# A change to a kernel

A Trainium2 kernel in raw Bass. Each change is traced through the code before it is run; then its result is given, and at the end why.

## The inputs

From the reference program:

~~~python
D_MODEL = 1024
BATCH = 1
SEQ = 512
DEPTH = 2
HEAD_DIM = 64
MLA_HEADS = 8
MLA_NOPE = 64
MLA_ROPE = 32
MLA_V = 64
MLA_Q_LORA = 384
MLA_KV_LORA = 256
ROPE_THETA = 10000.0
SWA_HEADS = 8
SWA_KV_HEADS = 2
SWA_WINDOW = 128
REL_BUCKETS = 32
REL_MAX_DIST = 128
FOX_HEADS = 16
D_FF = 4 * D_MODEL
D_PLE = 256
BLOCK_Q = 128
DN_ALPHA = (2 * DEPTH) ** 0.25
DN_BETA = (8 * DEPTH) ** -0.25
NORM_EPS = 1e-5
NEG_INF = -1e30
N_EVEN = (DEPTH + 1) // 2
N_ODD = DEPTH // 2
EVEN_SPLIT = (MLA_Q_LORA, MLA_KV_LORA, MLA_ROPE, SWA_HEADS * HEAD_DIM,
              SWA_KV_HEADS * HEAD_DIM, SWA_KV_HEADS * HEAD_DIM)
EVEN_IN = MLA_Q_LORA + MLA_KV_LORA + MLA_ROPE + (SWA_HEADS + 2 * SWA_KV_HEADS) * HEAD_DIM
EVEN_MIX = MLA_HEADS * MLA_V + SWA_HEADS * HEAD_DIM
ODD_SPLIT = (FOX_HEADS * HEAD_DIM, FOX_HEADS * HEAD_DIM, FOX_HEADS * HEAD_DIM, FOX_HEADS)
ODD_IN = 3 * FOX_HEADS * HEAD_DIM + FOX_HEADS
ODD_MIX = FOX_HEADS * HEAD_DIM
DEPTH_2 = 1
GLA_HEADS = 4
GLA_DK = 64
def setup_inputs(seed=0):
    out = dict(first_inputs(seed))
    for name, value in second_inputs(seed + 1).items():
        if name != "x":
            out[name + "_2"] = value
    return out
def setup_inputs(seed=0):
    import zlib
    import numpy as np
    out = dict(_drawn_inputs(seed))
    spreads = {}
    factors = {'ev_q_norm': 8.0,
     'ev_kv_norm': 8.0,
     'ev_sinks': 32.602,
     'ple_b_gate': 7.487,
     'b_gate_2': 8.0,
     'gla_norm_g_2': 7.882,
     'norm2_g_2': 4.797,
     'norm_f_g_2': 22.575,
     'rel_bias': 3.003}
    for name, (base, spread) in spreads.items():
        noise = np.random.default_rng([zlib.crc32(name.encode()), seed]).standard_normal(out[name].shape)
        drawn = base * np.exp(spread * noise) if base else spread * noise
        out[name] = __import__('jax').numpy.asarray(drawn.astype(out[name].dtype))
    for name, factor in factors.items():
        out[name] = (out[name] * factor).astype(out[name].dtype)
    return out
~~~

## The kernel

This version passes the check below. Parts that the changes do not touch are left out, as marked.

~~~python
from contextlib import ExitStack
import numpy as np
import concourse.bass as bass
from concourse import mybir
F32 = mybir.dt.float32
F32R = mybir.dt.float32r
ALU = mybir.AluOpType
ACT = mybir.ActivationFunctionType
P = 128
S = 512
T = S // P
D = 1024
KD = D // P
UNIT = 512
CHUNK = 2 * UNIT
RAW = 4
WS = 2
# ... lines 18 to 29 left out
PLE_K = 2
# ... lines 31 to 38 left out
FIRST, CHUNKS = {}, 0
for _name, _n in STAGES:
    FIRST[_name] = CHUNKS
# ... lines 42 to 44 left out
CAUSAL_S = [(0, 0), (2, 0), (0, 128), (1, 0)]
WINDOW_S = [(0, 0), (0, 128), (1, 0), (1, 256)]
CAUSAL_ORDER = [(3, 1), (0, 3), (2, 3), (1, 4)]
# ... lines 48 to 54 stand in the diff
def kind_of(h):
    return "mla" if h < MLA_H else "swa" if h < FOX0 else "fox"
# ... lines 57 to 71 left out
        self.engine, self.sem, self.n, self.extra = engine, sem, 0, 0
# ... lines 73 to 95 left out
def program(nc, d, out, stop=None):
    ctx = ExitStack()
    with ctx:
        def sb(name, shape, dt=F32, at=ctx):
            return at.enter_context(nc.sbuf_tensor(name, shape, dt))
        def sem(name):
            return ctx.enter_context(nc.semaphore(name))
        X = sb("X", [P, T, D])
        XTH = sb("XTH", [P, KD, S], F32R)
        XTL = sb("XTL", [P, KD, S], F32R)
        RW = sb("RW", [P, RAW, CHUNK])
        WH = sb("WH", [P, WS, CHUNK], F32R)
        WL = sb("WL", [P, WS, CHUNK], F32R)
        IDENT = sb("IDENT", [P, P])
        MASKROW = sb("MASKROW", [P, S])
        CHUNKTRI = sb("CHUNKTRI", [P, P])
        IDENT_R = sb("IDENT_R", [P, P], F32R)
# ... lines 113 to 118 stand in the diff
        STD = sb("STD", [P, T])
        RSTD = sb("RSTD", [P, T])
        NMR = sb("NMR", [P, T])
        MN = sb("MN", [P, 4, T])
        SM = sb("SM", [P, 4, T])
        ES = sb("ES", [P, 4, T])
        NB = sb("NB", [P, 4, T])
        PS = ctx.enter_context(nc.psum_tensor("PS", [P, 8, S], F32))
        PSF = PS[:, :, :].rearrange("p b n -> p (b n)")
        TRI = MASKROW[:, S - P:S]
        prepare = ExitStack()
        XS = sb("XS", [P, KD, S], at=prepare)
# ... lines 131 to 157 left out
        first = ExitStack()
# ... lines 159 to 182 left out
        second.close()
        attend.close()
# ... lines 185 to 198 stand in the diff
        EL = sb("EL", [P, PLE_K, S], F32R, at=embed)
        embed.close()
# ... lines 201 to 249 left out
        lo_split = sem("lo_split")
        chunk_used = sem("chunk_used")
        const_landed = sem("const_landed")
        vec_landed = sem("vec_landed")
        gate_landed = sem("gate_landed")
        bias_out = sem("bias_out")
        bias_stored = sem("bias_stored")
# ... lines 257 to 263 stand in the diff
        lat_std = sem("latent_std")
        lat_normed = sem("latent_normed")
# ... lines 266 to 291 left out
        tile_done = sem("tile_done")
# ... lines 293 to 295 left out
        centred = sem("centred")
        y_ready = sem("y_ready")
        x_turned = sem("x_turned")
        gated = sem("gated")
# ... lines 300 to 305 stand in the diff
        gla_const = sem("gla_landed")
        gla_small = sem("gla_small")
# ... lines 308 to 317 left out
        block = ctx.enter_context(nc.Block())
        boundaries = 8 if stop is None else stop + 1
# ... lines 320 to 325 stand in the diff
            with engine.Fori(0, 3) as r:
                for h in range(FOX0 + 2, FOX0 + 6):
# ... lines 328 to 331 left out
        def _(sp):
            def load(i, j):
                if j >= RAW:
                    sp.wait_ge(lo_split, j - RAW + 1 + RAW * i)
                sp.dma_start(RW[:, j % RAW, :], d["stream"][RAW * i + j]).then_inc(landed[j % RAW], 16)
# ... lines 337 to 340 left out
            last = ends[boundaries] if boundaries < 8 else CHUNKS
            cut = FIRST["out1"] + RAW
            over_chunks(sp, RAW, min(cut, last), load)
            if boundaries > 3:
                def load_row(h, r):
                    if h == FOX0:
                        sp.wait_ge(rows_stored, 16)
                    if h >= FOX0 + 2:
                        sp.wait_ge(masked, 4 * (h - 1) + 16 * r)
                    src = d["gate_rows"][bass.ds(h - FOX0 + 4 * r, 1), :].to_broadcast([P, S])
                    sp.dma_start(BC[:, h % 2, :], src).then_inc(bc_landed[h % 2], 16)
                fox_heads(sp, load_row)
# ... lines 353 to 365 stand in the diff
        @block.gpsimd
        def _(pool):
            own = Order(pool, pool_own)
            def cut(i, j):
                pool.wait_ge(landed[j % RAW], 16 * (j // RAW + 1) + 16 * i)
                if j >= WS:
                    pool.wait_ge(chunk_used, j - WS + 1 + RAW * i)
                pool.sem_inc(hi_split, 1)
# ... lines 374 to 378 left out
            def stage(hi, lo, src, done):
                own(pool.tensor_scalar(hi, src, 1.0, 1.0, ALU.mult, ALU.mult))
                pool.tensor_tensor(lo, src, hi.bitcast(F32), ALU.subtract).then_inc(done, 1)
            def stage_looped(hi, lo, src, done):
# ... lines 383 to 385 left out
                pool.tensor_tensor(lo, src, hi.bitcast(F32), ALU.subtract).then_inc(done, 1)
# ... lines 387 to 452 left out
            last = [FIRST["up1"], FIRST["ple1"], FIRST["gla"], FIRST["ffn"], CHUNKS][boundaries - 4]
            over_chunks(pool, FIRST["out1"] + WS - 1, last, cut)
        @block.tensor
        def _(pe):
            def mm(o, a, b, start, stop):
                return pe.matmul(o, a, b, start=start, stop=stop)
            def mm3(o, ah, al, bh, bl, start, stop):
                mm(o, ah, bh, start, False)
                mm(o, ah, bl, False, False)
                return mm(o, al, bh, False, stop)
# ... lines 463 to 471 stand in the diff
                        w = slice(u + col, u + col + P)
                        x = mm3(PS[:, bank + m, :], WH[:, cc % WS, w], WL[:, cc % WS, w],
# ... lines 474 to 482 stand in the diff
                        ts = slice(t * P, (t + 1) * P)
                        w = slice(u, u + UNIT)
                        x = mm3(PS[:, bank + t, :], h[:, k, ts], l[:, k, ts],
# ... lines 486 to 508 stand in the diff
                if h:
                    pe.wait_ge(masked, 4 * h + 16 * r)
                a = 0 if kind == "mla" else HD * (h % 2)
                rows = slice(a, a + (96 if kind == "mla" else HD))
                for i, _ in block_order(kind):
                    k0 = max(0, i - 1) * P if kind == "swa" else 0
                    n = (i + 1) * P - k0
                    bank, col = (WINDOW_S if kind == "swa" else CAUSAL_S)[i]
# ... lines 517 to 523 left out
            def turn(h, r):
# ... lines 525 to 529 left out
                for i in range(T):
                    k0 = max(0, i - 1) if window else 0
# ... lines 532 to 536 left out
            def pv(h, r):
                window = kind_of(h) == "swa"
                s, v, bank = h % 2, h // 2 % 2, 6 + h % 2
# ... lines 540 to 556 left out
            def attend_step(h, r, last):
# ... lines 558 to 561 left out
                    pv(h - 1, r)
# ... lines 563 to 607 stand in the diff
                x = mm(PS[:, h, 0:3 * P], REL[:, h:h + 1].to_broadcast([BUCKETS + 1, P]), ONEHOT[:, :], True, True)
            x.then_inc(proj, 1)
            pe.wait_ge(bias_out, 1)
            input_ready(1)
# ... lines 612 to 614 left out
            for k in range(KD):
# ... lines 616 to 618 left out
                for t in range(T):
                    ts = slice(t * P, (t + 1) * P)
# ... lines 621 to 625 left out
                if k % 2:
                    x.then_inc(chunk_used, 1)
            pe.wait_ge(evac, 2)
            c = FIRST["ckv"]
            for k in range(KD):
# ... lines 631 to 633 left out
                for t in range(T):
                    ts = slice(t * P, (t + 1) * P)
# ... lines 636 to 649 left out
            for n in range(6):
                half, k = n // 3, n % 3
# ... lines 652 to 658 left out
                if n % 2:
                    x.then_inc(chunk_used, 1)
# ... lines 661 to 667 left out
            x.then_inc(chunk_used, 1)
# ... lines 669 to 675 left out
            def block_end(b, name_out, name_up, name_down, groups, g0, k_tiles, k0):
                outward(FIRST[name_out])
# ... lines 678 to 686 stand in the diff
            if boundaries <= 1:
                return
# ... lines 689 to 701 stand in the diff
                    ts = slice(t * P, (t + 1) * P)
# ... lines 703 to 709 stand in the diff
            features(chunk0 + 8, 0)
# ... lines 711 to 739 left out
            if boundaries <= 4:
                return
# ... lines 742 to 754 stand in the diff
                    ts = slice(t * P, (t + 1) * P)
# ... lines 756 to 762 stand in the diff
            x.then_inc(gla_small, 1)
            pe.wait_ge(gla_prep, 3)
            tokens(c + 4, 4)
# ... lines 766 to 822 left out
            outward(FIRST["out2"])
# ... lines 824 to 832 stand in the diff
            M, A, SUB, MAX, MIN = ALU.mult, ALU.add, ALU.subtract, ALU.max, ALU.min
            def spread(ap, n, at=1):
                shape = list(ap.shape)
                return ap.unsqueeze(at).to_broadcast(shape[:at] + [n] + shape[at:])
            ve.memset(EPS[:, 0:1], LN_EPS)
            ve.memset(EPS[:, 1:2], RMS_EPS)
            ve.wait_ge(const_landed, CONST_ALL)
# ... lines 840 to 842 left out
            ve.tensor_scalar(NSINK[:, :], SINK[:, :], -1.0, None, M).then_inc(consts_made, 1)
# ... lines 844 to 850 stand in the diff
            ve.tensor_scalar(QS[:, :, :], PS[:, 0:4, :], -HD ** -0.5, None, M).then_inc(evac, 1)
            ve.wait_ge(chunk_used, FIRST["ckv"])
# ... lines 853 to 857 left out
            ve.wait_ge(chunk_used, FIRST["uq"])
# ... lines 859 to 873 left out
            ve.tensor_tensor(CMV[:, :, 1], CMV[:, :, 0], CMV[:, :, 1], A).then_inc(lat_sq, 1)
# ... lines 875 to 906 left out
            def mask(h, r):
# ... lines 908 to 914 left out
                for i, in_bank in block_order(kind):
                    n = min(i + 1, 2) * P if kind == "swa" else (i + 1) * P
                    at = (WINDOW_AT if kind == "swa" else CAUSAL_AT)[i]
                    bank, col = (WINDOW_S if kind == "swa" else CAUSAL_S)[i]
# ... lines 919 to 949 left out
            def probs_lo(h, r):
                n = 896 if kind_of(h) == "swa" else 1280
                ve.wait_ge(pt_hi, h + 1 + 4 * r)
                ve.tensor_tensor(PTL[:, h % 2, 0:n], PSF[:, 3 * S:3 * S + n],
                                 PTH[:, h % 2, 0:n].bitcast(F32), SUB).then_inc(pt_lo, 1)
            def out_lo(h, r):
                rows, tile = slice(HD * (h % 2), HD * (h % 2 + 1)), out_tile(h)
                ve.wait_ge(o_hi, h + 1 + 4 * r)
                ve.tensor_tensor(XTL[rows, tile + 2 * r, :], PS[rows, 6 + h % 2, :],
                                 XTH[rows, tile + 2 * r, :].bitcast(F32), SUB).then_inc(o_lo, 1)
# ... lines 960 to 980 left out
            added = [0]
# ... lines 982 to 988 stand in the diff
                            ve.wait_ge(tile_done, 3 * added[0] + t + 1)
                        else:
                            ve.wait_ge(chunk_used, end)
                        a = ALPHA if layer else 1.0
                        own(ve.scalar_tensor_tensor(X[:, t, :], X[:, t, :], a,
                                                    PSF[:, D * t:D * (t + 1)], M, A))
                    for j in range(2):
                        x = ve.bn_stats(BNS[:, t, 6 * j:6 * j + 6], X[:, t, UNIT * j:UNIT * (j + 1)])
                    own(x)
                    x = ve.bn_aggr(MV[:, t, :], BNS[:, t, :])
                    if not layer:
                        own(x)
                        x = ve.scalar_tensor_tensor(MV[:, t, 1:2], MV[:, t, 0:1], MV[:, t, 0:1],
                                                    MV[:, t, 1:2], M, A)
                    x.then_inc(var_ready, 1)
                def scale(t):
                    ve.wait_ge(std_ready, 4 * n + t + 1)
                    x = ve.reciprocal(RSTD[:, t:t + 1], STD[:, t:t + 1])
                    if layer:
# ... lines 1008 to 1090 stand in the diff
            hidden(FIRST["up0"], 0)
            split_hidden(FIRST["down0"], 32)
            boundary(1, FIRST["ple0"])
            if boundaries <= 2:
# ... lines 1095 to 1101 left out
            ve.tensor_tensor(SWL[:, :, :], SWR[:, :, :], SWH[:, :, :].bitcast(F32), SUB).then_inc(gates_z, 1)
# ... lines 1103 to 1106 left out
            ve.scalar_tensor_tensor(LA[:, :], LZ[:, :], -1.0, LZ[:, :], M, MAX).then_inc(gates_z, 1)
            ve.wait_ge(gates_ln, 1)
            ve.scalar_tensor_tensor(LF[:, :], LZ[:, :], 0.0, LA[:, :], MIN, SUB).then_inc(gates_log, 1)
            c = FIRST["fox"]
            ve.wait_ge(chunk_used, c + 4)
            ve.tensor_scalar(QF[:, 0:4, :], PS[:, 0:4, :], -HD ** -0.5, None, M).then_inc(evac, 1)
            ve.wait_ge(chunk_used, c + 8)
            ve.tensor_scalar(QF[:, 4:8, :], PS[:, 4:8, :], -HD ** -0.5, None, M).then_inc(evac, 1)
# ... lines 1115 to 1273 left out
            ve.tensor_tensor(CV[:, :, :], CV[:, :, :], GG[:, :, :], M).then_inc(gla_ve, 1)
            ve.wait_ge(gla_act, 5)
            ve.tensor_tensor(XTL[:, 0:4, :], PS[:, 0:4, :], XTH[:, 0:4, :].bitcast(F32), SUB).then_inc(gla_ve, 1)
# ... lines 1277 to 1283 left out
        def _(act):
            own = Order(act, act_own)
            F = ACT
            def load(o, i, done):
                act.dma_start(o, i).then_inc(done, 16)
            load(ONEHOT[:, :], d["onehot"], const_landed)
            load(REL[:, :], d["rel"], const_landed)
            load(XS[:, :, :], d["xt"], const_landed)
            load(IDENT[:, :], d["ident"], const_landed)
            load(MASKROW[:, :], d["maskrow"], const_landed)
# ... lines 1294 to 1299 stand in the diff
            for j in range(4):
                w = slice(2 * j, 2 * j + 2)
                act.copy(XTH[:, w, :], XS[:, w, :]).then_inc(xt_hi, 1)
# ... lines 1303 to 1308 left out
            act.activation(CSTD[:, :], CMV[:, :, 1], F.Sqrt, bias=EPS[:, 0:1]).then_inc(lat_std, 1)
            for f in range(5):
                act.wait_ge(lat_turned, f + 1)
                act.activation(CTH[:, f, :], PS[:, f, :], F.Copy, scale=GAIN[:, f:f + 1]).then_inc(lat_hi, 1)
            def exps(h, r):
                kind, s = kind_of(h), h % prob_slots(h)
                at = (WINDOW_AT + [896]) if kind == "swa" else (CAUSAL_AT + [1280])
                bias = NB if kind == "fox" else MN
# ... lines 1317 to 1350 left out
            def vectors(b):
                n = BOUND[b][2]
                load(G[:, 0, :], d["gain_rows"][n:n + 1, :].to_broadcast([P, D]), vec_landed)
                if BOUND[b][1] == "layer":
                    load(G[:, 1, :], d["bias_vecs"][n:n + 1, :].to_broadcast([P, D]), vec_landed)
            def boundary(b):
                add, kind, n = BOUND[b]
                layer = kind == "layer"
                def deviation(t):
                    act.wait_ge(var_ready, 4 * n + t + 1)
                    act.activation(STD[:, t:t + 1], MV[:, t, 1:2], F.Sqrt,
                                   bias=EPS[:, 0 if layer else 1:1 if layer else 2]).then_inc(std_ready, 1)
                def centre(t):
                    act.wait_ge(scale_ready, 4 * n + t + 1)
# ... lines 1365 to 1398 stand in the diff
            if boundaries <= 1:
                return
            act.wait_ge(y_ready, 4)
            vectors(1)
            embedding_inputs(0, 32)
            boundary(1)
            if boundaries <= 2:
                return
            embedding(0)
# ... lines 1408 to 1414 stand in the diff
            act.wait_ge(gates_z, 2)
            own(act.activation(LA[:, :], LA[:, :], F.Exp, scale=-1.0))
            act.activation(LA[:, :], LA[:, :], F.Ln, bias=1.0).then_inc(gates_ln, 1)
# ... lines 1418 to 1433 left out
            act.wait_ge(y_ready, 16)
            vectors(4)
            embedding_inputs(1, 64)
# ... lines 1437 to 1450 stand in the diff
            load(GN[:, :], d["gla_gain"].to_broadcast([P, DV]), gla_const)
            act.wait_ge(gla_prep, 4)
            own(act.activation(GA[:, :, :], GA[:, :, :], F.Exp, scale=-1.0))
            act.activation(GA[:, :, :], GA[:, :, :], F.Ln, bias=1.0).then_inc(gla_act, 1)
# ... lines 1455 to 1459 left out
            act.activation(KK[:, :, :], KK[:, :, :], F.Exp).then_inc(gla_act, 1)
            act.wait_ge(evac, 16)
            act.activation(GG[:, :, :], GG[:, :, :], F.Silu).then_inc(gla_act, 1)
            act.wait_ge(gla_prep, 8)
            act.copy(XTH[:, 4:8, :], CV[:, :, :]).then_inc(conv_hi, 1)
            act.wait_ge(gla_prep, 9)
            act.activation(OSTD[:, :], OMV[:, :, 1], F.Sqrt, bias=EPS[:, 1:2]).then_inc(gla_act, 1)
# ... lines 1467 to 1478 stand in the diff
                act.wait_ge(chunk_used, FIRST["ffn"] + 4 * (g + 1) + 8 * r)
                act.activation(GT[:, :, :], PS[:, bank:bank + 2, :], F.Silu).then_inc(gated, 1)
            gate(0, 0, 0)
            with act.Fori(0, 5) as r:
# ... lines 1483 to 1492 left out
def stream_of(i):
# ... lines 1494 to 1508 left out
    def dense(layer):
        up, down = i["w_up"][layer], i["w_down"][layer]
        g, e = i["ple_w_gate"][layer], i["ple_w_proj"][layer]
        out = [by_group(up), by_row(down)]
        for half in range(2):
# ... lines 1514 to 1547 left out
def kernel(**inputs):
# ... lines 1549 to 1553 left out
    arrays = dict(shape_constants())
# ... lines 1555 to 1558 left out
    arrays["rel"] = np.concatenate([i["rel_bias"], np.full((1, SWA_H), -BIG, f)])
    arrays["sinks"] = i["ev_sinks"]
    arrays["gains"] = np.ascontiguousarray(
        np.concatenate([i["ev_q_norm"][0], i["ev_kv_norm"][0]]).reshape(5, P).T)
# ... lines 1563 to 1568 stand in the diff
    arrays["w_gate"] = tiled(i["w_in_2"][0][:, 1536:1552])
    arrays["w_gate_up"] = np.concatenate([i["w_gate_up_2"][0], i["b_gate_2"]])
    arrays["conv_w"] = np.ascontiguousarray(i["conv_w_2"][0].reshape(3, T, P).transpose(2, 1, 0))
# ... lines 1572 to 1579 left out
    d["gate_rows"] = nc.dram_tensor("gate_rows", (RANK, S), F32, kind="Internal").ap()
# ... lines 1581 to 1584 left out
~~~

## The check

Each version is built for the chip and then run in the instruction-level simulator with its race detector on. The run must end, and the outputs must be finite and agree with the reference within bounds. A version can fail by a data race, a semaphore race, a deadlock, NaN or inf, wrong values, a read of memory that it has not written, or a refusal by the build. The simulator fills memory that was never written with NaN and refuses most reads of bytes that still belong to an earlier tile.

## Change 1, to the kernel above

~~~diff
--- before.py
+++ after.py
@@ -48,7 +48,7 @@
 WINDOW_ORDER = [(0, 2), (1, 2), (2, 4), (3, 4)]
 CAUSAL_T = [0, 512, 1024, 896]
 WINDOW_T = [0, 256, 512, 768]
-CONST_ALL = 16 * 10
+CONST_ALL = 16 * 12
 E_FIRST = 7
 E_FOX = 13
 FOX0 = 16
@@ -113,6 +113,8 @@
         TRI_R = sb("TRI_R", [P, P], F32R)
         CHUNKTRI_R = sb("CHUNKTRI_R", [P, P], F32R)
         EPS = sb("EPS", [P, 2])
+        GAINS = sb("GAINS", [P, 7, KD])
+        BIASES = sb("BIASES", [P, 4, KD])
         ONE = sb("ONE", [P, 1])
         MV = sb("MV", [P, T, 2])
         BNS = sb("BNS", [P, T, 12])
@@ -185,14 +187,15 @@
         dense = ExitStack()
         G = sb("G", [P, 2, D], at=dense)
         BG = sb("BG", [P, D], at=dense)
-        Y = sb("Y", [P, 2, D], at=dense)
         HT = sb("HT", [P, HT_TILES, S], at=dense)
         HSH = sb("HSH", [P, 2, S], F32R, at=dense)
         HSL = sb("HSL", [P, 2, S], F32R, at=dense)
         GT = sb("GT", [P, 2, S], at=dense)
+        YN = HT[:, 16:24, :].rearrange("p (t k) n -> p t (k n)", t=T)
+        YT = HT[:, 24:32, :]
         dense.close()
         embed = ExitStack()
-        _keep = sb("KEEP_DENSE", [P, 5, D], at=embed)
+        _keep = sb("KEEP_DENSE", [P, 3, D], at=embed)
         SG = sb("SG", [P, T, S], at=embed)
         ER = sb("ER", [P, PLE_K, S], at=embed)
         EH = sb("EH", [P, PLE_K, S], F32R, at=embed)
@@ -257,7 +260,8 @@
         bias_landed = sem("bias_landed")
         consts_made = sem("consts_made")
         xt_hi = sem("xt_hi")
-        xt_lo = sem("xt_lo")
+        xt_ready = sem("xt_ready")
+        yt_ready = sem("yt_ready")
         proj = sem("projected")
         evac = sem("evacuated")
         lat_sq = sem("latent_squares")
@@ -300,6 +304,7 @@
         relued = sem("hidden_out")
         hs_ready = sem("hidden_ready")
         emb_ready = sem("emb_ready")
+        emb_tile = sem("emb_tile")
         emb_z = sem("emb_z")
         emb_sig = sem("emb_sig")
         emb_x = sem("emb_x")
@@ -320,6 +325,7 @@
         BOUND = [(True, "layer", 0), (True, "layer", 1), (False, None, None), (True, "layer", 2),
                  (True, "layer", 3), (False, "rms", 4), (True, "rms", 5), (True, "rms", 6)]
         NORMS = [b for b in range(8) if BOUND[b][1]]
+        Y_BASE = [0, 4, 8, 12, 16, 20, 20, 20]
         def fox_heads(engine, body):
             for h in (FOX0, FOX0 + 1):
                 body(h, 0)
@@ -353,13 +359,14 @@
                 over_chunks(sp, cut, last, load)
             if boundaries == 8:
                 for t in range(T):
-                    sp.wait_ge(y_ready, 28 + t + 1)
+                    sp.wait_ge(y_ready, Y_BASE[7] + t + 1)
                     sp.dma_start(out[:, t, :], X[:, t, :]).then_inc(out_stored, 16)
                 sp.wait_ge(out_stored, 16 * T)
             if stop is not None:
                 if boundaries in (2, 5):
                     sp.wait_ge(gate_landed, 32 if boundaries == 2 else 64)
-                sp.wait_ge(y_ready, 4 * boundaries)
+                sp.wait_ge(y_ready, Y_BASE[boundaries])
+                sp.wait_ge(xt_ready, KD * (boundaries + 1))
                 sp.wait_ge(centred, 4 * sum(b < boundaries for b in NORMS))
                 sp.dma_start(out, X[:, :, :]).then_inc(out_stored, 16)
                 sp.wait_ge(out_stored, 16)
@@ -463,9 +470,12 @@
             def chunk(c, r=0, ready=True):
                 if ready:
                     pe.wait_ge(lo_split, c + 1 + r)
-            def features(c, bank, r=0, columns=(0, 128, 256, 384), k_tiles=KD):
+            def features(c, bank, r=0, new=0):
+                columns, k_tiles = (0, P, 2 * P, 3 * P), KD
                 for k in range(k_tiles):
                     cc, u = c + k // 2, UNIT * (k % 2)
+                    if new:
+                        pe.wait_ge(xt_ready, KD * (new - 1) + k + 1)
                     if k % 2 == 0:
                         chunk(cc, r)
                     for m, col in enumerate(columns):
@@ -474,9 +484,11 @@
                                 XTH[:, k, :], XTL[:, k, :], k == 0, k == k_tiles - 1)
                     if k % 2:
                         x.then_inc(chunk_used, 1)
-            def tokens(c, bank, h=XTH, l=XTL, k_tiles=KD):
+            def tokens(c, bank, h=XTH, l=XTL, k_tiles=KD, new=0):
                 for k in range(k_tiles):
                     cc, u = c + k // 2, UNIT * (k % 2)
+                    if new:
+                        pe.wait_ge(xt_ready, KD * (new - 1) + k + 1)
                     if k % 2 == 0:
                         chunk(cc)
                     for t in range(T):
@@ -486,23 +498,38 @@
                                 WH[:, cc % WS, w], WL[:, cc % WS, w], k == 0, k == k_tiles - 1)
                     if k % 2:
                         x.then_inc(chunk_used, 1)
-            def wide(c, r, h, l, first, last):
+            def wide(c, r, h, l, first, order=(0, 1, 2, 3), late=None):
                 chunk(c, r)
+                for t in order:
+                    if late and t == order[2]:
+                        pe.wait_ge(relued, late)
+                    x = wide_tile(t, c, h, l, first, False)
+                x.then_inc(chunk_used, 1)
+            def wide_tile(t, c, h, l, first, last):
+                ts = slice(t * P, (t + 1) * P)
+                for n in range(2):
+                    w = slice(UNIT * n, UNIT * (n + 1))
+                    x = mm3(PS[:, 2 * t + n, :], h[:, ts], l[:, ts],
+                            WH[:, c % WS, w], WL[:, c % WS, w], first, last)
+                return x
+            def wide_end(c, a, b, parts_ready=None):
+                chunk(c)
+                for t in (0, 1):
+                    wide_tile(t, c, *a, False, False)
+                if parts_ready:
+                    pe.wait_ge(hs_ready, parts_ready)
+                chunk(c + 1)
                 for t in range(T):
-                    ts = slice(t * P, (t + 1) * P)
-                    for n in range(2):
-                        w = slice(UNIT * n, UNIT * (n + 1))
-                        x = mm3(PS[:, 2 * t + n, :], h[:, ts], l[:, ts],
-                                WH[:, c % WS, w], WL[:, c % WS, w], first, last)
-                    if last and t < T - 1:
-                        x.then_inc(tile_done, 1)
-                x.then_inc(chunk_used, 1)
+                    if t >= 2:
+                        wide_tile(t, c, *a, False, False)
+                    x = wide_tile(t, c + 1, *b, False, True)
+                    x.then_inc(*((tile_done, 1) if t < T - 1 else (chunk_used, 2)))
             def outward(c):
-                for k in range(KD):
-                    wide(c + k, 0, XTH[:, k, :], XTL[:, k, :], k == 0, k == KD - 1)
+                for k in range(KD - 2):
+                    wide(c + k, 0, XTH[:, k, :], XTL[:, k, :], k == 0)
+                wide_end(c + KD - 2, *((XTH[:, k, :], XTL[:, k, :]) for k in (KD - 2, KD - 1)))
             def input_ready(n):
-                pe.wait_ge(xt_hi, 4 * n)
-                pe.wait_ge(xt_lo, 4 * n)
+                pe.wait_ge(xt_ready, KD * n)
             def qk(h, r):
                 kind, s = kind_of(h), item_slot(h)
                 pe.wait_ge(staged, staged_count(h) + (4 * r if h >= FOX0 else 0))
@@ -563,45 +590,66 @@
                 if h == last:
                     pv(h, r)
             def boundary(b):
+                add, kind, n = BOUND[b]
                 for t in range(T):
-                    pe.wait_ge(y_ready, 4 * b + t + 1)
-                    src = Y[:, t % 2, :] if BOUND[b][1] == "rms" else X[:, t, :]
+                    if kind:
+                        pe.wait_ge(centred, 4 * n + t + 1)
+                    else:
+                        pe.wait_ge(y_ready, Y_BASE[b] + t + 1)
+                    src = YN[:, t, :] if kind == "rms" else X[:, t, :]
                     for k in range(KD):
-                        x = pe.transpose(PS[:, 2 * t + k // 4, P * (k % 4):P * (k % 4 + 1)],
+                        x = pe.transpose(PS[:, 2 * t + k % 2, P * (k // 2):P * (k // 2 + 1)],
                                          src[:, k * P:(k + 1) * P], IDENT[:, :])
                     x.then_inc(x_turned, 1)
-            def hidden(c, groups, g0):
+            def hidden(c, groups, g0, new):
                 def one(g, r):
                     if g >= 2:
                         pe.wait_ge(relued, g0 + g - 1 + 2 * r)
-                    features(c + 4 * g, 4 * (g % 2), 8 * r)
+                    features(c + 4 * g, 4 * (g % 2), 8 * r, new if g == 0 else 0)
                 n = 2 + groups % 2
                 for g in range(n):
                     one(g, 0)
                 with pe.Fori(0, (groups - n) // 2) as r:
                     one(n, r)
                     one(n + 1, r)
-            def down(c, k_tiles, g_done, k0):
-                pe.wait_ge(relued, g_done)
-                def one(k, r, first, last):
+            def down(c, k_tiles, groups, g0, k0):
+                order = (0, 1, 2, 3) if groups % 2 == 0 else (2, 3, 0, 1)
+                pe.wait_ge(relued, g0 + groups - 1)
+                def one(k, r):
                     pe.wait_ge(hs_ready, k0 + k + 1 + 4 * r)
-                    wide(c + k, 4 * r, HSH[:, k % 2, :], HSL[:, k % 2, :], first, last)
+                    wide(c + k, 4 * r, HSH[:, k % 2, :], HSL[:, k % 2, :], k == 0,
+                         order, g0 + groups if k == 0 else None)
                 for k in range(4):
-                    one(k, 0, k == 0, False)
+                    one(k, 0)
                 n = (k_tiles - 8) // 4
                 with pe.Fori(0, n) as r:
                     for k in range(4, 8):
-                        one(k, r, False, False)
-                for k in range(4 + 4 * n, k_tiles):
-                    one(k, 0, False, k == k_tiles - 1)
-            def embedding(c, layer):
-                tokens(c, 0)
-                pe.wait_ge(emb_ready, layer + 1)
-                tokens(c + 4, 4, EH, EL, PLE_K)
-                pe.wait_ge(emb_z, 2 * layer + 1)
-                tokens(c + 5, 0)
-                pe.wait_ge(emb_x, 2 * layer + 1)
-                tokens(c + 9, 4, EH, EL, PLE_K)
+                        one(k, r)
+                for k in range(4 + 4 * n, k_tiles - 2):
+                    one(k, 0)
+                pe.wait_ge(hs_ready, k0 + k_tiles - 1)
+                wide_end(c + k_tiles - 2, *((HSH[:, k, :], HSL[:, k, :]) for k in (0, 1)),
+                         parts_ready=k0 + k_tiles)
+            def embedding(c, layer, new):
+                for half in range(2):
+                    c0 = c + 5 * half
+                    if half:
+                        pe.wait_ge(emb_z, 8 * layer + 4)
+                    tokens(c0, 0, new=0 if half else new)
+                    if half:
+                        pe.wait_ge(emb_x, 2 * layer + 1)
+                    else:
+                        pe.wait_ge(emb_ready, layer + 1)
+                    chunk(c0 + 4)
+                    for t in range(T):
+                        ts = slice(t * P, (t + 1) * P)
+                        for k in range(PLE_K):
+                            w = slice(UNIT * k, UNIT * (k + 1))
+                            x = mm3(PS[:, 4 + t, :], EH[:, k, ts], EL[:, k, ts],
+                                    WH[:, (c0 + 4) % WS, w], WL[:, (c0 + 4) % WS, w], k == 0, k == 1)
+                        x.then_inc(emb_tile, 1)
+                    pe.wait_ge(emb_tile, 8 * layer + 4 * half + 4)
+                    pe.sem_inc(chunk_used, 1)
             pe.wait_ge(const_landed, CONST_ALL)
             pe.wait_ge(consts_made, 1)
             for h in range(SWA_H):
@@ -678,9 +726,8 @@
                 boundary(b)
                 if boundaries == b + 1:
                     return
-                input_ready(b + 2)
-                hidden(FIRST[name_up], groups, g0)
-                down(FIRST[name_down], k_tiles, g0 + groups, k0)
+                hidden(FIRST[name_up], groups, g0, b + 2)
+                down(FIRST[name_down], k_tiles, groups, g0, k0)
             pe.wait_ge(o_lo, 16)
             pe.wait_ge(o_hi, 16)
             block_end(0, "out0", "up0", "down0", 8, 0, 32, 0)
@@ -689,13 +736,12 @@
             boundary(1)
             if boundaries <= 2:
                 return
-            input_ready(3)
-            embedding(FIRST["ple0"], 0)
+            embedding(FIRST["ple0"], 0, 3)
             boundary(2)
             if boundaries <= 3:
                 return
-            input_ready(4)
             chunk0 = FIRST["fox"]
+            features(chunk0, 0, new=4)
             pe.wait_ge(gates_z, 1)
             for t in range(T):
                 for k in range(KD):
@@ -703,7 +749,6 @@
                     x = mm3(PS[:, 4, RANK * t:RANK * (t + 1)], XTH[:, k, ts], XTL[:, k, ts],
                             SWH[:, k, :], SWL[:, k, :], k == 0, k == KD - 1)
             x.then_inc(gates_logit, 1)
-            features(chunk0, 0)
             pe.wait_ge(gates_z, 2)
             features(chunk0 + 4, 4)
             pe.wait_ge(evac, 8)
@@ -742,13 +787,12 @@
             boundary(4)
             if boundaries <= 5:
                 return
-            input_ready(6)
-            embedding(FIRST["ple1"], 1)
+            embedding(FIRST["ple1"], 1, 6)
             boundary(5)
             if boundaries <= 6:
                 return
             c = FIRST["gla"]
-            input_ready(7)
+            features(c, 0, new=7)
             pe.wait_ge(gla_prep, 1)
             for t in range(T):
                 for k in range(KD):
@@ -756,7 +800,6 @@
                     x = mm3(PS[:, 4, RANK * t:RANK * (t + 1)], XTH[:, k, ts], XTL[:, k, ts],
                             TWH[:, k, :], TWL[:, k, :], k == 0, k == KD - 1)
             x.then_inc(gla_small, 1)
-            features(c, 0)
             pe.wait_ge(gla_prep, 2)
             for t in range(T):
                 x = pe.transpose(PS[0:RANK, 5, t * P:(t + 1) * P], PA[:, t, :], IDENT[:, :])
@@ -824,9 +867,8 @@
             boundary(6)
             if boundaries <= 7:
                 return
-            input_ready(8)
-            hidden(FIRST["ffn"], 11, 16)
-            down(FIRST["down2"], 22, 27, 64)
+            hidden(FIRST["ffn"], 11, 16, 8)
+            down(FIRST["down2"], 22, 11, 16, 64)
         @block.vector
         def _(ve):
             own = Order(ve, ve_own)
@@ -844,7 +886,7 @@
             for j in range(4):
                 w = slice(2 * j, 2 * j + 2)
                 ve.wait_ge(xt_hi, j + 1)
-                ve.tensor_tensor(XTL[:, w, :], XS[:, w, :], XTH[:, w, :].bitcast(F32), SUB).then_inc(xt_lo, 1)
+                ve.tensor_tensor(XTL[:, w, :], XS[:, w, :], XTH[:, w, :].bitcast(F32), SUB).then_inc(xt_ready, 2)
             ve.wait_ge(proj, 1)
             ve.tensor_scalar(QM[:, :, 0:3 * P], PS[:, :, 0:3 * P], -1.0, None, M).then_inc(bias_out, 1)
             ve.wait_ge(chunk_used, FIRST["cq"])
@@ -982,7 +1024,6 @@
             def boundary(b, end):
                 add, kind, n = BOUND[b]
                 layer = kind == "layer"
-                vecs = 0 if n is None else 32 * (n + 1) if n < 4 else 128 + 16 * (n - 3)
                 def residual(t):
                     if add:
                         if t < T - 1:
@@ -1008,83 +1049,99 @@
                         own(x)
                         x = ve.tensor_scalar(NMR[:, t:t + 1], MV[:, t, 0:1], RSTD[:, t:t + 1], -1.0, M, M)
                     x.then_inc(scale_ready, 1)
-                def affine(t):
-                    ve.wait_ge(centred, 4 * n + t + 1)
-                    if t == 0:
-                        ve.wait_ge(vec_landed, vecs)
-                    y = Y[:, t % 2, :] if kind == "rms" and b < 7 else X[:, t, :]
-                    x = ve.tensor_tensor(y, y, G[:, 0, :], M)
-                    if layer:
-                        own(x)
-                        x = ve.tensor_tensor(y, y, G[:, 1, :], A)
-                    x.then_inc(y_ready, 1)
-                for t in range(T + 3):
-                    if kind:
-                        if t < T:
-                            residual(t)
-                        if 1 <= t <= T:
+                if kind:
+                    for t in range(T):
+                        residual(t)
+                        if t:
                             scale(t - 1)
-                        if 2 <= t <= T + 1:
-                            affine(t - 2)
-                    if t >= 3 and b < 7:
-                        low(b, t - 3)
+                    scale(T - 1)
+                if b < 7:
+                    for k in range(KD):
+                        ve.wait_ge(yt_ready, KD * b + k + 1)
+                        own(ve.tensor_copy(XTH[:, k, :], YT[:, k, :]))
+                        ve.tensor_tensor(XTL[:, k, :], YT[:, k, :], XTH[:, k, :].bitcast(F32),
+                                         SUB).then_inc(xt_ready, 1)
+                if layer or b == 7:
+                    ve.wait_ge(vec_landed, 32 * (n + 1) if layer else 144)
+                    for t in range(T):
+                        ve.wait_ge(centred, 4 * n + t + 1)
+                        x = ve.tensor_tensor(X[:, t, :], X[:, t, :], G[:, 0, :], M)
+                        if layer:
+                            own(x)
+                            x = ve.tensor_tensor(X[:, t, :], X[:, t, :], G[:, 1, :], A)
+                        x.then_inc(y_ready, 1)
+                    ve.wait_ge(y_ready, Y_BASE[b] + T)
                 added[0] += add
-            def low(b, t):
-                ve.wait_ge(xt_hi, 4 * (b + 1) + t + 1)
-                w = slice(t * P, (t + 1) * P)
-                src = PSF[:, D * t:D * (t + 1)].rearrange("p (k n) -> p k n", k=KD)
-                ve.tensor_tensor(XTL[:, :, w], src, XTH[:, :, w].bitcast(F32), SUB).then_inc(xt_lo, 1)
+            def squares(c, r0, g, r):
+                ve.wait_ge(chunk_used, c + 4 * (g + 1) + 8 * r)
+                h = HT[:, bass.ds(4 * g + 8 * r, 4), :]
+                ve.tensor_scalar(h, PS[:, 4 * (g % 2):4 * (g % 2) + 4, :], 0.0, None, MAX).then_inc(relued, 1)
+                ve.wait_ge(relued, r0 + g + 1 + 2 * r)
+                own(ve.tensor_tensor(h, h, h, M))
             def hidden(c, r0):
-                with ve.Fori(0, 4) as r:
+                with ve.Fori(0, 3) as r:
                     own.extra = 2 * r
-                    for g in range(2):
-                        ve.wait_ge(chunk_used, c + 4 * (g + 1) + 8 * r)
-                        h = HT[:, bass.ds(4 * g + 8 * r, 4), :]
-                        ve.tensor_scalar(h, PS[:, 4 * g:4 * g + 4, :], 0.0, None, MAX).then_inc(relued, 1)
-                        ve.wait_ge(relued, r0 + g + 1 + 2 * r)
-                        own(ve.tensor_tensor(h, h, h, M))
+                    squares(c, r0, 0, r)
+                    squares(c, r0, 1, r)
                 own.extra = 0
-                own.n += 6
+                own.n += 4
+                squares(c, r0, 6, 0)
+                split_tile(0)
+                split_tile(1)
+                squares(c, r0, 7, 0)
             def gated_hidden(c, r0):
                 def one(g, bank, r):
                     ve.wait_ge(gated, g + 1 + 2 * r)
                     h = HT[:, bass.ds(2 * g + 4 * r, 2), :]
                     ve.tensor_tensor(h, PS[:, bank + 2:bank + 4, :], GT[:, :, :], M).then_inc(relued, 1)
                 one(0, 0, 0)
-                with ve.Fori(0, 5) as r:
+                with ve.Fori(0, 4) as r:
                     one(1, 4, r)
                     one(2, 0, r)
+                one(9, 4, 0)
+                ve.wait_ge(relued, r0 + 10)
+                split_tile(0)
+                split_tile(1)
+                one(10, 0, 0)
                 ve.wait_ge(relued, r0 + 11)
+            def split_tile(k, r=0):
+                h = HT[:, k + 2 * r, :]
+                own(ve.tensor_copy(HSH[:, k % 2, :], h))
+                ve.tensor_tensor(HSL[:, k % 2, :], h, HSH[:, k % 2, :].bitcast(F32), SUB).then_inc(hs_ready, 1)
             def split_hidden(c, k_tiles):
-                with ve.Fori(0, k_tiles // 2) as r:
+                with ve.Fori(0, k_tiles // 2 - 1) as r:
                     own.extra = 2 * r
-                    for k in range(2):
+                    for k in (2, 3):
                         ve.wait_ge(chunk_used, c + k - 1 + 2 * r)
-                        h = HT[:, k + 2 * r, :]
-                        own(ve.tensor_copy(HSH[:, k, :], h))
-                        ve.tensor_tensor(HSL[:, k, :], h, HSH[:, k, :].bitcast(F32), SUB).then_inc(hs_ready, 1)
+                        split_tile(k, r)
                 own.extra = 0
-                own.n += k_tiles - 2
+                own.n += k_tiles - 4
             def embedding(c, layer):
                 ve.wait_ge(gate_landed, 32 * (layer + 1))
                 own(ve.tensor_copy(EH[:, :, :], ER[:, :, :]))
                 ve.tensor_tensor(EL[:, :, :], ER[:, :, :], EH[:, :, :].bitcast(F32), SUB).then_inc(emb_ready, 1)
                 for half in range(2):
                     w = slice(UNIT * half, UNIT * (half + 1))
+                    n = 8 * layer + 4 * half
                     ve.wait_ge(chunk_used, c + 5 * half + 4)
-                    ve.tensor_tensor(SG[:, :, :], PS[:, 0:4, :], spread(BG[:, w], T), A).then_inc(emb_z, 1)
-                    ve.wait_ge(chunk_used, c + 5 * half + 5)
-                    ve.wait_ge(emb_sig, 2 * layer + half + 1)
-                    ve.tensor_tensor(SG[:, :, :], SG[:, :, :], PS[:, 4:8, :], M).then_inc(emb_x, 1)
-                    ve.wait_ge(emb_x, 2 * layer + half + 1)
                     for t in range(T):
+                        ve.tensor_tensor(SG[:, t, :], PS[:, t, :], BG[:, w], A).then_inc(emb_z, 1)
+                    for t in range(T):
+                        ve.wait_ge(emb_tile, n + t + 1)
+                        ve.wait_ge(emb_sig, n + t + 1)
+                        x = ve.tensor_tensor(SG[:, t, :], SG[:, t, :], PS[:, 4 + t, :], M)
+                        if t < T - 1:
+                            own(x)
+                        else:
+                            x.then_inc(emb_x, 1)
+                            ve.wait_ge(emb_x, 2 * layer + half + 1)
                         x = ve.tensor_tensor(X[:, t, w], X[:, t, w], SG[:, t, :], A)
                         if half and layer == 0:
                             x.then_inc(y_ready, 1)
                     if half == 0 or layer:
                         own(x)
                 if layer == 0:
-                    ve.wait_ge(y_ready, 12)
+                    ve.wait_ge(y_ready, Y_BASE[2] + T)
             boundary(0, FIRST["up0"])
             if boundaries <= 1:
                 return
@@ -1294,6 +1351,8 @@
             load(CHUNKTRI[:, :], d["chunktri"], const_landed)
             load(ROPET[:, :], d["rope"], const_landed)
             load(GAIN[:, :], d["gains"], const_landed)
+            load(GAINS[:, :, :], d["gain_cols"], const_landed)
+            load(BIASES[:, :, :], d["bias_cols"], const_landed)
             load(SINK[:, :], d["sinks"].to_broadcast([P, SWA_H]), const_landed)
             load(X[:, :, :], d["x"], const_landed)
             act.wait_ge(const_landed, CONST_ALL)
@@ -1365,34 +1424,38 @@
                     if layer:
                         x = act.activation(X[:, t, :], X[:, t, :], F.Identity, bias=NMR[:, t:t + 1],
                                            scale=RSTD[:, t:t + 1])
-                    elif b < 7:
-                        if t >= 2:
-                            act.wait_ge(x_turned, 4 * b + t - 1)
-                        x = act.activation(Y[:, t % 2, :], X[:, t, :], F.Copy, scale=RSTD[:, t:t + 1])
                     else:
-                        x = act.activation(X[:, t, :], X[:, t, :], F.Copy, scale=RSTD[:, t:t + 1])
+                        x = act.activation(YN[:, t, :] if b < 7 else X[:, t, :], X[:, t, :], F.Copy,
+                                           scale=RSTD[:, t:t + 1])
                     x.then_inc(centred, 1)
-                def high(t):
-                    act.wait_ge(x_turned, 4 * b + t + 1)
-                    w = slice(t * P, (t + 1) * P)
-                    src = PSF[:, D * t:D * (t + 1)].rearrange("p (k n) -> p k n", k=KD)
-                    act.copy(XTH[:, :, w], src).then_inc(xt_hi, 1)
-                for t in range(T + 3):
-                    if kind:
-                        if t < T:
-                            deviation(t)
-                        if 1 <= t <= T:
+                if kind:
+                    for t in range(T):
+                        deviation(t)
+                        if t:
                             centre(t - 1)
-                    if t >= 3 and b < 7:
-                        high(t - 3)
+                    centre(T - 1)
+                if b < 7:
+                    act.wait_ge(x_turned, 4 * (b + 1))
+                    by_tile = PSF.rearrange("p (t e k n) -> p e k t n", t=T, e=2, k=KD // 2)
+                    for k in range(KD):
+                        src, o = by_tile[:, k % 2, k // 2], YT[:, k, :].rearrange("p (t n) -> p t n", t=T)
+                        if layer:
+                            x = act.activation(o, src, F.Identity, bias=BIASES[:, n, k:k + 1],
+                                               scale=GAINS[:, n, k:k + 1])
+                        elif kind:
+                            x = act.activation(o, src, F.Copy, scale=GAINS[:, n, k:k + 1])
+                        else:
+                            x = act.copy(o, src)
+                        x.then_inc(yt_ready, 1)
             def embedding_inputs(layer, tiles_split):
                 act.wait_ge(hs_ready, tiles_split)
                 load(ER[:, :, :], d["pt"][layer], gate_landed)
                 load(BG[:, :], d["gate_bias"][layer:layer + 1, :].to_broadcast([P, D]), gate_landed)
             def embedding(layer):
                 for half in range(2):
-                    act.wait_ge(emb_z, 2 * layer + half + 1)
-                    act.activation(SG[:, :, :], SG[:, :, :], F.Sigmoid).then_inc(emb_sig, 1)
+                    for t in range(T):
+                        act.wait_ge(emb_z, 8 * layer + 4 * half + t + 1)
+                        act.activation(SG[:, t, :], SG[:, t, :], F.Sigmoid).then_inc(emb_sig, 1)
             act.wait_ge(o_lo, 16)
             vectors(0)
             boundary(0)
@@ -1408,7 +1471,7 @@
             boundary(2)
             if boundaries <= 3:
                 return
-            act.wait_ge(y_ready, 12)
+            act.wait_ge(xt_ready, 4 * KD)
             load(SWR[:, :, :], d["w_forget"], fox_landed)
             load(BF[:, :], d["b_forget"].to_broadcast([P, RANK]), fox_landed)
             load(STEPS[:, :], d["steps"], fox_landed)
@@ -1437,14 +1500,11 @@
             boundary(4)
             if boundaries <= 5:
                 return
-            act.wait_ge(y_ready, 20)
-            vectors(5)
             embedding(1)
             boundary(5)
             if boundaries <= 6:
                 return
-            act.wait_ge(y_ready, 24)
-            act.wait_ge(x_turned, 24)
+            act.wait_ge(xt_ready, 7 * KD)
             load(TWR[:, :, :], d["w_gate"], gla_const)
             load(WG[:, :], d["w_gate_up"], gla_const)
             load(CW[:, :, :], d["conv_w"], gla_const)
@@ -1467,12 +1527,10 @@
             act.wait_ge(gla_pe, 13)
             act.copy(XTH[:, 0:4, :], PS[:, 0:4, :]).then_inc(gla_act, 1)
             act.wait_ge(gla_ve, 14)
-            vectors(6)
+            vectors(7)
             boundary(6)
             if boundaries <= 7:
                 return
-            act.wait_ge(y_ready, 28)
-            vectors(7)
             def gate(g, bank, r):
                 if g:
                     act.wait_ge(relued, 16 + g + 2 * r)
@@ -1563,6 +1621,9 @@
     arrays["gain_rows"] = np.stack([i["ln1_g"][0], i["ln2_g"][0], i["ln1_g"][1], i["ln2_g"][1],
                                     i["norm1_g_2"][0], i["norm2_g_2"][0], i["norm_f_g_2"]])
     arrays["bias_vecs"] = np.stack([i["ln1_b"][0], i["ln2_b"][0], i["ln1_b"][1], i["ln2_b"][1]])
+    by_feature = lambda v: np.ascontiguousarray(v.reshape(-1, KD, P).transpose(2, 0, 1))
+    arrays["gain_cols"] = by_feature(arrays["gain_rows"])
+    arrays["bias_cols"] = by_feature(arrays["bias_vecs"])
     arrays["gate_bias"] = i["ple_b_gate"]
     arrays["w_forget"] = tiled(i["od_w_in"][0][:, 3 * D:])
     arrays["b_forget"] = i["od_b_f"]
~~~

### Trace

1. The diff, in its order.
 - `CONST_ALL` becomes 16*12. `GAINS` (224 B) and `BIASES` (128 B) are added.
 - `Y` is dropped. `YN` is HT tiles 16..23 and `YT` is HT tiles 24..31. `KEEP_DENSE` falls from 5 to 3 rows of D.
 - `xt_lo` becomes `xt_ready`. `yt_ready`, `emb_tile` and `Y_BASE` are new. SP's final waits use `Y_BASE` and `xt_ready`.
 - PE `features` and `tokens` wait on `xt_ready` per k. `wide` is split into `wide`, `wide_tile` and `wide_end`. `input_ready` waits only `xt_ready`.
 - PE `boundary` waits `centred` or `y_ready` and lays transposes in bank `2*t + k%2`. `hidden`, `down` and `embedding` are reshaped, and the feature passes move ahead of the gate products.
 - Vector: `xt_ready` rises by 2 in the prologue. `affine` moves behind the split of `YT`. `hidden`, `gated_hidden`, `split_hidden` and `embedding` are reordered.
 - ACT: two loads are added, `high` is replaced by eight per-k evacuations into `YT`, and the `vectors` calls and waits move.
 - Host: `gain_cols` and `bias_cols` are added.

2. Constants. The count was ten loads of 16 and two loads are added on the same semaphore, giving 192 = 16*12. `by_feature` turns [7, 1024] into [128, 7, 8] and [4, 1024] into [128, 4, 8], which match the tiles. `GAINS[:, n, k:k + 1]` is a [P,1] pointer operand for ACT, written before `act.wait_ge(const_landed, CONST_ALL)`. Closed.

3. Does the alias of embed and dense hold? `G` and `BG` take 2D+1D = 3D, equal to `KEEP_DENSE`. HT begins at 3D, `YN` at 11D and `YT` at 15D. `SG`, `ER`, `EH` and `EL` take 5D, ending at 8D, below `YN`. `ER` is loaded after `hs_ready` shows every HT tile split. No overlap arises.

4. Norm counters. `y_ready` gets 4 at b0, 4 at b1, 4 in embedding 0, 4 at b3, 4 at b4 and 4 at b7, giving bases 0, 4, 8, 12, 16, 20, 20, 20, as in `Y_BASE`. `vec_landed` goes 32, 64, 96, 128, then `vectors(7)` has kind "rms" with one load, so 144, the value waited for. `vectors(1)` follows `y_ready` 4, after the last read of `G` in boundary 0. Counts agree.

5. Could the delayed affine overwrite X while PE transposes it? The first affine follows eight waits on `yt_ready`, and ACT raises that only after `act.wait_ge(x_turned, 4 * (b + 1))`. All transposes have therefore read X. That line closes it.

6. `wide_end` holds two chunks. Chunk c+1 needs `chunk_used` at c, reached once the earlier chunks are counted, and WS = 2 holds both. Its last matmul adds 2, so the total stays one per chunk. `tile_done` gains 3 per residual boundary, as `3 * added[0] + t + 1` expects.

7. Vector's `own` counts. `hidden` runs 3 trips of two own increments, 2 counted while tracing plus `own.n += 4`, which is 6. `split_hidden` with 32 tiles runs 15 trips of two, 2 + 28 = 30. Both agree.

8. Boundary 2 PSUM reuse. PE transposes tile t into banks 2t and 2t+1 after `y_ready` 8+t+1. Vector has by then read banks 0..3 and bank 4+t. At t=2 banks 4 and 5 are already read, and at t=3 banks 6 and 7 are read. Closed.

9. The evacuation at boundary 0. PE writes feature tile k of token tile t at bank `2*t + k % 2`, columns `P*(k//2)`. ACT runs `for k in range(KD)` with `src = by_tile[:, k % 2, k // 2]`. Flat address is t*1024 + e*512 + (k//2)*128 + n.
 - k=0 reads banks 0, 2, 4, 6, columns 0..127.
 - k=1 reads banks 1, 3, 5, 7, columns 0..127.
 - k=2 reads banks 0, 2, 4, 6, columns 128..255.
 - k=7 reads banks 1, 3, 5, 7, columns 384..511.
 Each bank is still being read until k=6 or k=7.

10. When may PE first overwrite bank 0? `hidden(FIRST[name_up], groups, g0, b + 2)` calls `features(c, 0, 0, 2)`. Its wait is `pe.wait_ge(xt_ready, KD * (new - 1) + k + 1)`, which is 9 at k=0. The prologue raised `xt_ready` four times by 2, to 8. Vector's split of k=0 waits `yt_ready` ≥ 1 and raises `xt_ready` to 9. PE then issues, with `start` true, matmuls into `PS[:, 0..3, :]`, all 512 columns of each.

11. Is there another order between those matmuls and ACT's k=1..7? Value 9 implies only `yt_ready` 1, that is ACT's k=0 done. `chunk(cc, r)` waits `lo_split`, which concerns the weight chunk. It can be ready beforehand, since its slot opens on `chunk_used`, raised by `outward` before the boundary. At boundary 0 PE's own `boundary(b)` has only waits on `centred`. The removed `input_ready(b + 2)` waited for the complete input and so for all evacuations; the replacement waits tile by tile. At k=1 the wait is 10, and only at k=7 does it reach 16, after the banks have been written seven times. No line closes this.

12. The overlap is the same bytes. PE's k=0 product into banks 0 and 2 covers columns 128..255, which ACT reads at k=2; bank 1 is read at k=1. ACT would pick up partial products for `YT` tiles. The Trainium skill's PSUM page also says that TensorE writing while ScalarE reads one bank and quadrant raises a collision, even at disjoint columns. Both a data race and a bank conflict follow.

13. The other early starts are similar: `embedding(FIRST["ple0"], 0, 3)` runs `tokens(c0, 0, new=3)` into banks 0..3 after 17, and `features(chunk0, 0, new=4)` starts after 25. Each precedes ACT's remaining reads.

14. Weighing. Space and the visible counts hold, and no cycle of waits appears: ACT does not wait on PE inside the evacuation loop. The unordered PE write of banks 0..3 against ACT's reads of k=1..7 first arises right after boundary 0, in every full run. Wrong numbers would follow too, but the race detector is met at the access itself. The forecast is a data race in PSUM.

Verdict before the run: it fails with a data race (chance of passing: 4 in 100).

### Result

The version failed with a data race.

~~~text
PsumBankConflict: PSUM bank conflict (core 0): PE WRITE(PS) and the earlier Activation READ(PS) both use PSUM bank 0, partitions 0-31, and nothing orders them: the earlier instruction is Activation instruction #143 and engine PE is only synchronized with Activation instructions through #139.
Prior Instruction I-10293 : ACT Activation out=[dt.float32@HT_set+14336:[[16384, 128], [1, 512]]] in=[dt.float32@PS_set+256:[[4096, 128], [1024, 4], [1, 128]], dt.float32@BIASES_set+4:[[32, 128], [1, 1]], dt.float32@GAINS_set+4:[[56, 128], [1, 1]], 0] func=ActivationFunctionType.Identity  update:S[yt_ready]++1
Current Instruction I-2156 :  PE Matmult wait:S[lo_split]>=26 out=[dt.float32@PS_set:[[4096, 128], [1, 512]]] in=[dt.float32r@XTH_set:[[4096, 128], [1, 512]], dt.float32r@WH_set+1024:[[2048, 128], [1, 128]]] start_tensor_calc=True stop_tensor_calc=False tile_size=(128, 128) tile_position=(0, 0) 
~~~

## Trying a fix

Steps 10 and 11 found this. Activation #139 is the k=0 evacuation; #143, reading `PS_set+256` with `GAINS_set+4`, is k=4. The Matmult writing bank 0 knows only #139. Before its first product, PE needs all eight `yt_ready` counts, in `features` and, by step 13, `tokens`.

~~~diff
--- before.py
+++ after.py
@@ -473,4 +473,6 @@
             def features(c, bank, r=0, new=0):
                 columns, k_tiles = (0, P, 2 * P, 3 * P), KD
+                if new:
+                    pe.wait_ge(yt_ready, KD * (new - 1))
                 for k in range(k_tiles):
                     cc, u = c + k // 2, UNIT * (k % 2)
@@ -486,4 +488,6 @@
                         x.then_inc(chunk_used, 1)
             def tokens(c, bank, h=XTH, l=XTL, k_tiles=KD, new=0):
+                if new:
+                    pe.wait_ge(yt_ready, KD * (new - 1))
                 for k in range(k_tiles):
                     cc, u = c + k // 2, UNIT * (k % 2)
~~~

Boundary b brings `yt_ready` to 8*(b+1), and its consumer has `new` = b+2, so the wait covers exactly ACT's eight reads. ACT's loop needs nothing further from PE, so no cycle arises. The per-tile `xt_ready` waits stay, letting products start before the last split. The remaining risk is a later fault in the reordered embedding, gate or GLA parts, some of whose lines are left out; the printed counts there agree. Chance of passing: 83 in 100.

The patched version passed the check.

The run confirms that no reported conflict or other failure remains in the simulator; the patched version was not run on a chip. The patch cures the fault: each `new` pass starts after ACT's reads. It gives up overlap of those products with the evacuation. "Before its first product, PE needs all eight" overstates: that product writes bank 0, last read at k=6, so seven suffice there; banks 1 and 3 need eight.

## Why change 1 failed

The rule that decides the case is on the Trainium skill's PSUM page: no two engines may access one PSUM bank and quadrant at the same time, so such accesses have to be ordered. Before the change, `input_ready(b + 2)` waited for the whole input and so for all of ACT's reads. That page measures `PSUM_COLLISION` and wrong reads on trn2, so a chip run in which the two accesses overlap would be harmed. The matmul also overwrites the columns that ACT has yet to read, so a write that comes wholly before the read gives ACT wrong values as well.

The trace in hindsight. The forecast was right, and steps 10 and 11 decided it; both hold. Step 12 named k=1 and k=2, which are unordered too. The result bears out step 11 that `chunk` does not order PE after ACT's reads: the reported matmul itself waits on `lo_split` and is still unordered with ACT. That part of step 11 rested on left-out `lo_split` code. The failing run stopped before step 13's later boundaries and showed no wrong numbers of the kind that step 14 expected; the patched version orders the step 13 sites through the same `yt_ready` wait, put in both `features` and `tokens`.

To carry over. When a wait for a whole input is replaced by per-tile waits, check what else the old wait covered, above all whether another engine's remaining accesses to a PSUM bank and quadrant are ordered before the next write to that bank and quadrant.
